# A change to a kernel

A Trainium2 kernel in Tile. Each change is traced through the code before it is run; then its result is given, and at the end why.

## The inputs

From the reference program:

~~~python
D_MODEL = 1024
BATCH = 1
SEQ = 2048
DEPTH = 2
N_MIXERS = 2
EPS = 1e-6
SSM_EXPAND = 2
SSM_D_INNER = SSM_EXPAND * D_MODEL
SSM_HEAD_DIM = 64
SSM_HEADS = SSM_D_INNER // SSM_HEAD_DIM
SSM_GROUPS = 8
SSM_HEADS_PER_GROUP = SSM_HEADS // SSM_GROUPS
SSM_STATE = 128
SSM_CONV = 4
SSM_CHUNK = 128
SSM_BC_DIM = SSM_GROUPS * SSM_STATE
SSM_CONV_DIM = SSM_D_INNER + 2 * SSM_BC_DIM
SSM_IN_DIM = SSM_D_INNER + SSM_CONV_DIM + SSM_HEADS
ATT_HEAD_DIM = 64
ATT_Q_HEADS = D_MODEL // ATT_HEAD_DIM
ATT_KV_HEADS = 4
ATT_GQA = ATT_Q_HEADS // ATT_KV_HEADS
ATT_WIDTH = ATT_Q_HEADS * ATT_HEAD_DIM
ATT_KV_WIDTH = ATT_KV_HEADS * ATT_HEAD_DIM
ATT_IN_DIM = 2 * ATT_WIDTH + 2 * ATT_KV_WIDTH
WINDOW = 128
ATT_BLOCK = 128
ROPE_THETA = 500000.0
ROPE_DIM = ATT_HEAD_DIM // 4
N_SSM_LAYERS = (DEPTH + 1) // 2
N_ATT_LAYERS = DEPTH // 2
kernel_name = "hybrid_ssd_swa_sink_trunk"
_drawn_inputs = setup_inputs
def setup_inputs(seed: int = 0) -> dict:
    key = jax.random.key(seed)
    ks = jax.random.split(key, 16)
    f32 = jnp.float32
    nS, nA = N_SSM_LAYERS, N_ATT_LAYERS
    x = jax.random.normal(ks[0], (BATCH, SEQ, D_MODEL), f32)
    positions = jnp.broadcast_to(jnp.arange(SEQ, dtype=jnp.int32), (BATCH, SEQ))
    pre_norm = 1.0 + 0.1 * jax.random.normal(ks[1], (DEPTH, D_MODEL), f32)
    post_norm = 1.0 + 0.1 * jax.random.normal(ks[2], (DEPTH, D_MODEL), f32)
    ssm_w_in = jax.random.normal(ks[3], (nS, D_MODEL, SSM_IN_DIM), f32) * D_MODEL ** -0.5
    ssm_conv_w = jax.random.normal(ks[4], (nS, SSM_CONV, SSM_CONV_DIM), f32) * SSM_CONV ** -0.5
    ssm_conv_b = 0.02 * jax.random.normal(ks[5], (nS, SSM_CONV_DIM), f32)
    dt0 = jnp.exp(jax.random.uniform(ks[6], (nS, SSM_HEADS), f32)
                  * (np.log(0.1) - np.log(0.001)) + np.log(0.001)).astype(f32)
    ssm_dt_bias = dt0 + jnp.log(-jnp.expm1(-dt0))
    ssm_a_log = jnp.log(jax.random.uniform(ks[7], (nS, SSM_HEADS), f32, 1.0, 16.0))
    ssm_d = 1.0 + 0.1 * jax.random.normal(ks[8], (nS, SSM_HEADS), f32)
    ssm_gate_norm = 1.0 + 0.1 * jax.random.normal(ks[9], (nS, SSM_D_INNER), f32)
    ssm_w_out = jax.random.normal(ks[10], (nS, SSM_D_INNER, D_MODEL), f32) * SSM_D_INNER ** -0.5
    att_w_in = jax.random.normal(ks[11], (nA, D_MODEL, ATT_IN_DIM), f32) * D_MODEL ** -0.5
    att_sinks = 0.5 * jax.random.normal(ks[12], (nA, ATT_Q_HEADS), f32)
    att_w_out = jax.random.normal(ks[13], (nA, ATT_WIDTH, D_MODEL), f32) * ATT_WIDTH ** -0.5
    return {"x": x, "positions": positions, "pre_norm": pre_norm, "post_norm": post_norm,
            "ssm_w_in": ssm_w_in, "ssm_conv_w": ssm_conv_w, "ssm_conv_b": ssm_conv_b,
            "ssm_dt_bias": ssm_dt_bias, "ssm_a_log": ssm_a_log, "ssm_d": ssm_d,
            "ssm_gate_norm": ssm_gate_norm, "ssm_w_out": ssm_w_out,
            "att_w_in": att_w_in, "att_sinks": att_sinks, "att_w_out": att_w_out}
def setup_inputs(seed=0):
    import zlib
    import numpy as np
    out = dict(_drawn_inputs(seed))
    spreads = {}
    factors = {'att_sinks': 8.0}
    for name, (base, spread) in spreads.items():
        noise = np.random.default_rng([zlib.crc32(name.encode()), seed]).standard_normal(out[name].shape)
        drawn = base * np.exp(spread * noise) if base else spread * noise
        out[name] = __import__('jax').numpy.asarray(drawn.astype(out[name].dtype))
    for name, factor in factors.items():
        out[name] = (out[name] * factor).astype(out[name].dtype)
    return out
~~~

## The kernel

This version passes the check below. Parts that the changes do not touch are left out, as marked.

~~~python
import math
from contextlib import ExitStack
import numpy as np
import concourse.bass as bass
import concourse.tile as tile
from concourse import mybir
from concourse._compat import with_exitstack
from concourse.masks import make_identity
F32 = mybir.dt.float32
F32R = mybir.dt.float32r
I32 = mybir.dt.int32
U32 = mybir.dt.uint32
# ... lines 13 to 17 left out
P = 128
T = 2048
D = 1024
KD = D // P
DI = 2048
NG = 8
NH = 32
BLK = 512
EPS = 1e-6
# ... lines 27 to 33 left out
def drain(g):
    for _ in g:
        pass
def interleave(main, cost, side, n_side):
    done, at = 0, 0.0
    for w in main:
        at += w
        want = min(n_side, int(at * n_side / cost))
        while done < want:
            next(side, None)
            done += 1
    drain(side)
class Trunk:
    def __init__(self, tc, io, out):
        self.tc = tc
        self.nc = tc.nc
        self.io = io
        self.out = out
    def consts(self, pool):
        nc = self.nc
        self.ident = pool.tile([P, P], F32, name="ident")
        make_identity(nc, self.ident)
        self.identr = pool.tile([P, P], F32R, name="identr")
        nc.vector.tensor_copy(self.identr, self.ident)
        self.ones = pool.tile([P, P], F32, name="ones")
        nc.gpsimd.memset(self.ones, 1.0)
        self.triu = pool.tile([P, P], F32, name="triu")
        nc.gpsimd.affine_select(self.triu, self.ones, pattern=[[1, P]], compare_op=ALU.is_ge,
# ... lines 62 to 64 left out
    def rsqrt(self, out, ss, scale, eps, eng_scale=None):
        nc = self.nc
        nc.vector.tensor_scalar(out, ss, scale, eps, ALU.mult, ALU.add)
        nc.gpsimd.tensor_tensor(out, out, self.mhalf, ALU.pow)
    def mm3(self, ps, sh, sl, mh, ml, first, last):
        nc = self.nc
        nc.tensor.matmul(ps, sh, mh, start=first, stop=False)
        nc.tensor.matmul(ps, sh, ml, start=False, stop=False)
        nc.tensor.matmul(ps, sl, mh, start=False, stop=last)
    def prep(self, src, b, wn, hs, rss=None):
        nc = self.nc
# ... lines 76 to 98 stand in the diff
                nc.vector.tensor_tensor(lv, pt, hv.bitcast(F32), ALU.subtract)
            yield 3.0
    def split_w(self, src, cols):
        nc = self.nc
        kt = src.shape[0] // P
        raw = self.wp.tile([P, kt, cols], F32, tag="wr", name="wraw")
        nc.sync.dma_start(raw, src.rearrange("(k p) c -> p k c", p=P))
        hi = self.wp.tile([P, kt, cols], F32R, tag="wh", name="whi")
        nc.scalar.activation(hi, raw, AF.Copy)
        lo = self.wp.tile([P, kt, cols], F32R, tag="wl", name="wlo")
        nc.gpsimd.tensor_tensor(lo, raw, hi.bitcast(F32), ALU.subtract)
        return hi, lo
    def rope_tables(self, wp):
        nc = self.nc
        NT = T // P
        pi = wp.tile([NT, P], I32, name="posi")
        nc.sync.dma_start(pi, self.io["positions"][0].rearrange("(i p) -> i p", p=P))
        pf = wp.tile([NT, P], F32, name="posf")
        nc.vector.tensor_copy(pf, pi)
        pt = self.tp.tile([P, NT], F32, tag="tr", name="pt")
        nc.tensor.transpose(pt, pf, self.ident[0:NT, 0:NT])
        ang = wp.tile([P, NT, 8], F32, name="ang")
        for j in range(8):
            nc.vector.tensor_scalar(ang[:, :, j], pt, float(np.float32(500000.0 ** (-j / 8.0))), None, ALU.mult)
# ... lines 123 to 125 left out
        nc.vector.tensor_scalar(n, n, magic, None, ALU.add)
        nc.vector.tensor_scalar(n, n, magic, None, ALU.subtract)
        nh = wp.tile([P, NT, 8], F32, name="rnh")
        nc.vector.tensor_scalar(nh, n, 1.0 / 4096, None, ALU.mult)
        nc.vector.tensor_scalar(nh, nh, magic, None, ALU.add)
        nc.vector.tensor_scalar(nh, nh, magic, None, ALU.subtract)
        nc.vector.tensor_scalar(nh, nh, 4096.0, None, ALU.mult)
        nc.vector.tensor_tensor(n, n, nh, ALU.subtract)
        left, parts = 2 * math.pi, []
        for bits in (9, 21):
            c = math.floor(left * 2.0 ** bits) / 2.0 ** bits
            parts.append(c)
            left -= c
        parts.append(float(np.float32(left)))
        for c in parts:
            for m in (nh, n):
                nc.vector.scalar_tensor_tensor(ang, m, -c, ang, ALU.mult, ALU.add)
# ... lines 143 to 147 left out
        nc.vector.tensor_scalar(n, n, -1.0, math.pi / 2, ALU.mult, ALU.add)
        nc.scalar.activation(self.cs2[:, :, 0:8], n, AF.Sin)
        nc.vector.tensor_copy(self.cs2[:, :, 8:16], self.cs2[:, :, 0:8])
        nc.scalar.activation(self.junk[:, 0:8], n[:, 0, :], AF.Tanh)
    def out_load(self, pool, tag, w_out, k0, scale):
        nc = self.nc
        hi = pool.tile([P, 4, D], F32R, tag=tag, name="oh")
# ... lines 155 to 161 stand in the diff
            nc.vector.scalar_tensor_tensor(lo[:, j, :], raw, sc, hi[:, j, :].bitcast(F32), ALU.mult, ALU.subtract)
        return hi, lo
    def out_piece(self, st, ws, src, i, k0, nk, kt, gated):
        nc = self.nc
        ts = slice(i * P, (i + 1) * P)
        yr = self.wp.tile([P, nk, P], F32, tag="wr", name="yr")
        nc.sync.dma_start(yr, src[k0 * P:(k0 + nk) * P, ts].rearrange("(k p) t -> p k t", p=P))
        yh = self.wp.tile([P, nk, P], F32R, tag="wh", name="yh")
        nc.scalar.activation(yh, yr, AF.Copy)
        yl = self.wp.tile([P, nk, P], F32R, tag="wl", name="yl")
        nc.gpsimd.tensor_tensor(yl, yr, yh.bitcast(F32), ALU.subtract)
        if gated:
# ... lines 174 to 180 stand in the diff
        for k in range(nk):
            hi, lo = ws[(k0 + k) // 4]
            j = (k0 + k) % 4
            for m, (y, w) in enumerate(((yh, hi), (yh, lo), (yl, hi))):
                for h in range(2):
                    nc.tensor.matmul(st["u"][h], y[:, k, :], w[:, j, 512 * h:512 * h + 512],
                                     start=k0 + k == 0 and m == 0, stop=k0 + k == kt - 1 and m == 2)
            yield 1.3
    def out_finish(self, st, i, xin, xout, pw, gated, rs=None):
        nc = self.nc
# ... lines 191 to 197 stand in the diff
            nc.scalar.activation(self.junk[:, 512 * h:512 * h + 512], st["u"][h], AF.Square, accum_out=s2[:, h:h + 1])
        q = small("q")
        nc.vector.tensor_tensor(q, s2[:, 0:1], s2[:, 1:2], ALU.add)
# ... lines 201 to 209 stand in the diff
            nc.vector.tensor_tensor(q, q, r1, ALU.mult)
            self.rsqrt(s, q, 1.0 / D, EPS)
# ... lines 212 to 218 stand in the diff
            nc.vector.tensor_tensor(xt[:, hs], v[:, hs], xt[:, hs], ALU.add)
            nc.sync.dma_start(xout[ts, hs], xt[:, hs])
        if rs is not None:
            ss = small("ss")
            nc.scalar.activation(self.junk, xt, AF.Square, accum_out=ss)
            self.rsqrt(rs, ss, 1.0 / D, EPS)
    def att(self, ctx, x1, oT, wn, rs1, hs0, wout, sts):
        nc, io = self.nc, self.io
        w_in = io["att_w_in"][0]
        KO, VO, GO = QW, QW + KVW, QW + 2 * KVW
        if True:
            wp = self.pool(ctx, "c_w", 2)
            cp = self.pool(ctx, "c_c")
            ap = self.pool(ctx, "c_a", 2)
            cpp = self.pool(ctx, "c_p", 1, space=PSUM)
            nsink = cp.tile([P, 16], F32, name="nsink")
            nc.sync.dma_start(nsink, io["att_sinks"][0].partition_broadcast(P))
            nc.vector.tensor_scalar(nsink, nsink, -1.0, None, ALU.mult)
            tril = cp.tile([P, P], F32, name="tril")
            nc.gpsimd.affine_select(tril, self.ones, pattern=[[-1, P]], compare_op=ALU.is_ge,
                                    fill=0.0, base=0, channel_multiplier=1)
            mprev = cp.tile([P, P], F32, name="mprev")
            nc.vector.tensor_tensor(mprev, self.ones, self.triu, ALU.subtract)
            tmask = tril.bitcast(U32).unsqueeze(1).to_broadcast([P, 2, P])
            ksave = [cp.tile([P, 2, P], F32R, name=f"ksave{n}") for n in range(4)]
            vsave = [cp.tile([P, 64], F32, name=f"vsave{n}") for n in range(4)]
            NS = 64
            S = [dict() for _ in range(NS)]
            gates = {}
            hss = {}
            def load_qkv(kv):
                ws = []
                for k in range(KD):
                    raw = wp.tile([P, 384], F32, tag="qr", name="qr", bufs=4)
                    rows = slice(k * P, (k + 1) * P)
                    nc.sync.dma_start(raw[:, 0:256], w_in[rows, 256 * kv:256 * kv + 256])
                    nc.sync.dma_start(raw[:, 256:320], w_in[rows, KO + 64 * kv:KO + 64 * kv + 64])
                    nc.sync.dma_start(raw[:, 320:384], w_in[rows, VO + 64 * kv:VO + 64 * kv + 64])
                    hi = wp.tile([P, 384], F32R, tag="qh", name="qh", bufs=10)
                    nc.scalar.activation(hi, raw, AF.Copy)
                    lo = wp.tile([P, 384], F32R, tag="ql", name="ql", bufs=10)
                    nc.gpsimd.tensor_tensor(lo, raw, hi.bitcast(F32), ALU.subtract)
# ... lines 261 to 268 left out
                    ps = self.pp.tile([P, BLK], F32, tag="pj", name="ps")
# ... lines 270 to 274 left out
            def proj(n, ws, hs):
                hf, kv, i = n // 32, n // 8 % 4, n % 8
                hi, lo = hs[i // 4]
                sl = slice((i % 4) * P, (i % 4) * P + P)
                ps = self.pp.tile([P, 6, 64], F32, tag="pj", name="ps")
# ... lines 280 to 306 left out
            def stage_a(n):
                hf, kv, i = n // 32, n // 8 % 4, n % 8
                qs, ks = S[n]["qs"], S[n]["ks"]
                tq = self.tp.tile([P, 4, P], F32, tag="tr", name="tq")
# ... lines 311 to 314 left out
                tk = self.pp.tile([P, 2, P], F32, tag="pj", name="tk")
# ... lines 316 to 331 left out
            def stage_b(n):
                hf, kv, i = n // 32, n // 8 % 4, n % 8
                first = hf == 0 and i == 0
# ... lines 335 to 358 left out
                for r in range(4):
                    nc.scalar.activation(s[:, r, :], s[:, r, :], AF.Exp, bias=nm[:, r:r + 1], scale=0.125,
                                         accum_out=ds[:, r:r + 1])
# ... lines 362 to 365 left out
            def stage_c(n):
                hf, kv, i = n // 32, n // 8 % 4, n % 8
                p = S[n]["p"]
                tt = self.tp.tile([P, 4, P], F32, tag="tr", name="tt")
                for r in range(4):
                    nc.tensor.transpose(tt[:, r, :], p[:, r, :], self.ident)
                pc = ap.tile([P, 4, P], F32, tag="pc", name="pc")
                nc.vector.tensor_tensor(pc, tt, self.triu.unsqueeze(1).to_broadcast([P, 4, P]), ALU.mult)
                pp = None
                if not (hf == 0 and i == 0):
                    pp = ap.tile([P, 4, P], F32, tag="pp", name="pp")
                    nc.vector.tensor_tensor(pp, tt, mprev.unsqueeze(1).to_broadcast([P, 4, P]), ALU.mult)
                S[n].update(pc=pc, pp=pp)
            def stage_d(n):
                hf, kv, i = n // 32, n // 8 % 4, n % 8
                pc, pp, vt = S[n]["pc"], S[n]["pp"], S[n]["vt"]
                ot = cpp.tile([P, 2, P], F32, tag="o", name="ot")
                vp = None
                if pp is not None:
                    vp = S[n - 1]["vt"] if i else vsave[kv]
                pv = pc.rearrange("p (a e) i -> p e a i", e=2)
                for e in range(2):
                    nc.tensor.matmul(ot[64 * e:64 * e + 64], vt, pv[:, e], start=True, stop=pp is None)
                if pp is not None:
                    pv = pp.rearrange("p (a e) i -> p e a i", e=2)
# ... lines 391 to 400 left out
                if i % 2 == 1:
                    t0 = (8 * hf + i - 1) * P
                    nc.sync.dma_start(
                        oT[256 * kv:256 * kv + 256, t0:t0 + 2 * P].rearrange("(a p) t -> p a t", p=P), og)
            def lagged(f, n):
                if 0 <= n < NS:
                    f(n)
            gate = iter(())
            head = iter(())
            hs = hs0
            for n in range(NS + 3):
# ... lines 412 to 420 stand in the diff
                        ws = load_qkv(kv)
                    if i % 4 == 0:
                        drain(gate)
# ... lines 424 to 434 stand in the diff
                    def heads():
                        for j in range(2):
                            yield from self.out_piece(sts[j], wout, oT, j, 0, 4, KD, False)
                    head = heads()
                def part(last=False):
                    next(pr, None)
                    next(gate, None)
                    next(head, None)
                    if n % 4 != 3:
                        next(gate, None) if not last else None
# ... lines 445 to 459 stand in the diff
        def bcast(ap, n, name):
            t = pool.tile([P, n], F32, name=name)
            nc.sync.dma_start(t, ap.partition_broadcast(P))
            return t
        self.abc = bcast(io["ssm_a_log"][0], NH, "abc")
        nc.scalar.activation(self.abc, self.abc, AF.Exp)
        nc.vector.tensor_scalar(self.abc, self.abc, -1.0, None, ALU.mult)
        self.dtb = bcast(io["ssm_dt_bias"][0], NH, "dtb")
        d = bcast(io["ssm_d"][0], NH, "dall")
        self.dch = pool.tile([P, NH // 2], F32, name="dch")
        d2 = d.rearrange("p (t two) -> p t two", two=2)
        nc.vector.tensor_copy(self.dch[0:64], d2[0:64, :, 0])
# ... lines 472 to 478 stand in the diff
        pt = self.tp.tile([P, P], F32, tag="tr", name="pt")
        nc.tensor.transpose(pt, rw, self.ident)
        nc.vector.tensor_scalar(self.cw.rearrange("p k t -> p (k t)"), pt, 0.5, None, ALU.mult)
        pt = self.tp.tile([P, 32], F32, tag="tr", name="pt")
        nc.tensor.transpose(pt, rb, self.ident[0:32, 0:32])
        nc.vector.tensor_scalar(self.cb, pt, 0.5, None, ALU.mult)
        nc.sync.dma_start(rg, io["ssm_gate_norm"][0].rearrange("(t p) -> t p", p=P))
        pt = self.tp.tile([P, 16], F32, tag="tr", name="pt")
        nc.tensor.transpose(pt, rg, self.ident[0:16, 0:16])
        nc.vector.tensor_scalar(self.gn, pt, 0.5, None, ALU.mult)
        self.halo = pool.tile([P, 32, 3], F32, name="halo")
        self.hsave = [pool.tile([P, 256], F32, name=f"hsave{g}") for g in range(NG)]
    def dt_proj(self, pool, hs, tabs, atd):
        nc, io = self.nc, self.io
        raw = self.wp.tile([P, KD, NH], F32, tag="wr", name="dtraw")
        nc.sync.dma_start(raw, io["ssm_w_in"][0][:, DTOFF:DTOFF + NH].rearrange("(k p) c -> p k c", p=P))
        ws = self.wp.tile([P, KD, 2, NH], F32R, tag="wh", name="dtw")
        nc.scalar.activation(ws[:, :, 0, :], raw, AF.Copy)
        nc.gpsimd.tensor_tensor(ws[:, :, 1, :], raw, ws[:, :, 0, :].bitcast(F32), ALU.subtract)
        tps = self.tp.tile([P, 8, 2, NH], F32, tag="tr", name="tps")
        for s in range(2):
            ps = self.pp.tile([2 * NH, BLK], F32, tag="pj", name="ps")
            for k in range(KD):
# ... lines 502 to 513 stand in the diff
        vf = tmp[:, 0, :]
        u = tmp[:, 1, :]
        nc.scalar.activation(u, vf, AF.Abs)
        nc.scalar.activation(u, u, AF.Exp, scale=-1.0)
        s = tmp[:, 2, :]
        nc.vector.tensor_scalar(s, u, 2.0, None, ALU.add)
        yield
        nc.vector.reciprocal(s, s)
        yield
        nc.vector.tensor_tensor(s, s, u, ALU.mult)
        q = tmp[:, 3, :]
# ... lines 525 to 528 left out
        for c in cs[1:]:
            yield
            nc.vector.scalar_tensor_tensor(r, r, c, q, ALU.add, ALU.mult)
        nc.vector.scalar_tensor_tensor(r, r, 2.0, s, ALU.add, ALU.mult)
        yield "tables"
        dt = pool.tile([P, 8, NH], F32, tag="dt", name="dt", bufs=1)
        dtf = dt.rearrange("p c h -> p (c h)")
        nc.vector.scalar_tensor_tensor(dtf, vf, 0.0, r, ALU.max, ALU.add)
        a = v
        nc.vector.tensor_tensor(a, dt, self.abc.unsqueeze(1).to_broadcast([P, 8, NH]), ALU.mult)
        acp = self.pp.tile([P, 256], F32, tag="pj", name="acp")
        nc.tensor.matmul(acp, self.triu, vf, start=True, stop=True)
        acs = pool.tile([P, 8, NH], F32, tag="acs", name="acs", bufs=1)
        acsf = acs.rearrange("p c h -> p (c h)")
        nc.vector.tensor_copy(acsf, acp)
        tot = self.pp.tile([P, 256], F32, tag="pj", name="tot")
        nc.tensor.matmul(tot, self.ones, vf, start=True, stop=True)
        cd = pool.tile([P, 8, NH], F32, tag="cd", name="cd", bufs=1)
        nc.scalar.activation(cd.rearrange("p c h -> p (c h)"), tot, AF.Exp)
        w2 = pool.tile([P, 8, NH], F32, tag="w2", name="w2", bufs=1)
        w2f = w2.rearrange("p c h -> p (c h)")
        nc.vector.tensor_tensor(w2f, tot, acsf, ALU.subtract)
# ... lines 551 to 566 stand in the diff
                "x0": (XOFF + 2 * g * P, 2 * g), "x1": (XOFF + (2 * g + 1) * P, 2 * g + 1),
                "z0": (2 * g * P, None), "z1": ((2 * g + 1) * P, None)}
        order = [(n, s) for n in plan for s in range(2)]
# ... lines 570 to 579 stand in the diff
                yield from preps[1]
            col, ct = plan[name]
# ... lines 582 to 595 stand in the diff
                nc.vector.scalar_tensor_tensor(zz, zz, 1.0, ps, ALU.add, ALU.mult)
                res[name, s] = zz
                continue
            raw = ap.tile([P, 3 + BLK], F32, tag="raw", name="raw", bufs=2)
            if hf == 0 and s == 0:
                nc.vector.memset(raw[:, 0:3], 0.0)
            else:
                nc.vector.tensor_copy(raw[:, 0:3], self.halo[:, ct, :])
            nc.scalar.activation(raw[:, 3:3 + BLK], ps, AF.Copy)
            if not (hf == 1 and s == 1):
                nc.vector.tensor_copy(self.halo[:, ct, :], raw[:, BLK:BLK + 3])
            acc = ap.tile([P, BLK], F32, tag="cacc", name="acc", bufs=2)
            nc.scalar.activation(acc, ps, AF.Identity, bias=self.cb[:, ct:ct + 1],
                                 scale=self.cw[:, 3, ct:ct + 1])
            for j in range(3):
                nc.vector.scalar_tensor_tensor(acc, raw[:, j:j + BLK], self.cw[:, j, ct:ct + 1],
                                               acc, ALU.mult, ALU.add)
            sx = ap.tile([P, BLK], F32, tag=name, name="sx", bufs=4 if name in ("B", "C") else 3)
            nc.scalar.activation(sx, acc, AF.Tanh)
            nc.vector.scalar_tensor_tensor(sx, sx, 1.0, acc, ALU.add, ALU.mult)
            res[name, s] = sx
    def ssm_scan(self, sp, yp, tabs, hf, g, res, yT):
        nc = self.nc
        dt, acs, cd, w2, atd = (tabs[k] for k in ("dt", "acs", "cd", "w2", "atd"))
        hprev = self.hsave[g] if hf else None
# ... lines 621 to 627 stand in the diff
        def stage1(c):
            ab = abs_[c]
# ... lines 630 to 636 stand in the diff
            nc.tensor.matmul(pt[:, 3, :], Bt[:, sl], Ct[:, sl], start=True, stop=True)
            xv = pt[:, 0:2, :].rearrange("p a (h d) -> p (a h) d", d=64)
# ... lines 639 to 649 stand in the diff
            for r in range(4):
                nc.scalar.activation(dec[:, r, :], ab[:, r, :], AF.Relu, scale=-1.0,
                                     bias=acs[:, c, 4 * g + r:4 * g + r + 1])
            ce = None
            if not (hf == 0 and c == 0):
                ce = ab
                nc.scalar.activation(ce, ab, AF.Exp)
# ... lines 657 to 669 stand in the diff
            elif not (hf == 1 and c == 7):
                hb = cd[:, c, 4 * g:4 * g + 4].unsqueeze(2).to_broadcast([P, 4, 64])
                hd = sp.tile([P, 4, 64], F32, tag="hd", name="hd", bufs=1)
                nc.gpsimd.tensor_tensor(hd, hprev.rearrange("p (h d) -> p h d", d=64), hb, ALU.mult)
                nc.vector.tensor_tensor(hn, hd.rearrange("p h d -> p (h d)"), sps, ALU.add)
            yt = yp.tile([P, 2, P], F32, tag="y", name="yt", bufs=2)
            for pr in range(2):
                for e in range(2):
                    r = 2 * pr + e
                    nc.tensor.matmul(yt[64 * e:64 * e + 64, pr, :], xd[:, r, :], dec[:, r, :],
                                     start=True, stop=ce is None)
                if ce is not None:
                    for e in range(2):
                        r = 2 * pr + e
                        nc.tensor.matmul(yt[64 * e:64 * e + 64, pr, :], hprev[:, 64 * r:64 * r + 64], ce[:, r, :],
                                         start=False, stop=True)
            for pr in range(2):
                xx = res[f"x{pr}", s]
                yv = ysb[:, pr, (o % 2) * P:(o % 2) * P + P]
                nc.vector.scalar_tensor_tensor(yv, xx[:, sl], self.dch[:, 2 * g + pr:2 * g + pr + 1],
                                               yt[:, pr, :], ALU.mult, ALU.add)
                nc.gpsimd.tensor_tensor(yv, yv, res[f"z{pr}", s][:, sl], ALU.mult)
            return hn
        load(0)
        load(1)
        st = stage1(0)
        yield
        for c in range(8):
# ... lines 698 to 708 stand in the diff
                nc.sync.dma_start(
                    yT[2 * g * P:(2 * g + 2) * P, t0:t0 + 2 * P].rearrange("(a p) t -> p a t", p=P), ysb)
            yield
    def pool(self, ctx, name, bufs=1, **kw):
        return ctx.enter_context(self.tc.tile_pool(name=name, bufs=bufs, reuse_waits="tile", **kw))
    def bcast(self, pool, ap, **kw):
        t = pool.tile([P, D], F32, name="bc", **kw)
        self.nc.sync.dma_start(t, ap.partition_broadcast(P))
        return t
    def run(self, ctx):
        tc, nc, io = self.tc, self.nc, self.io
        dp = ctx.enter_context(tc.tile_pool(name="scratch", bufs=1, space=DRAM))
        yT = dp.tile([DI, T], F32, name="yT")
        x1 = dp.tile([T, D], F32, name="x1")
        atds = [dp.tile([64, 512], F32, name=f"atd{hf}") for hf in range(2)]
        oT = dp.tile([D, T], F32, name="oT")
# ... lines 725 to 731 stand in the diff
        self.tp = self.pool(ctx, "tp", 1, space=PSUM)
        self.consts(cp)
        self.junk = cp.tile([P, D], mybir.dt.bfloat16, name="junk")
# ... lines 735 to 771 stand in the diff
        wn = self.bcast(cp, io["pre_norm"][1], tag="wn")
        rs1 = cp.tile([P, T // P], F32, name="rs1")
        hs = []
        with ExitStack() as bctx:
            bp = self.pool(bctx, "b_w", 4)
            bc = self.pool(bctx, "b_c")
            ws += [self.out_load(bp, "bw", w_out, 8 + 4 * j, scale) for j in range(2)]
            pw = self.bcast(bc, io["post_norm"][0])
            for i in range(T // P):
                if i > 1:
# ... lines 782 to 788 stand in the diff
                if i == 2:
                    self.rope_tables(bc)
        ws, sts = [], [dict() for _ in range(T // P)]
        with ExitStack() as cctx:
            self.att(cctx, x1, oT, wn, rs1, hs, ws, sts)
        with ExitStack() as dctx:
            dc = self.pool(dctx, "d_c")
            pw = self.bcast(dc, io["post_norm"][1])
            for i in range(T // P):
                for k0 in (0, 4):
                    if i < 2 and k0 == 0:
                        continue
                    drain(self.out_piece(sts[i], ws, oT, i, k0, 4, KD, False))
                self.out_finish(sts[i], i, x1, self.out, pw, False)
def trunk(tc, io, out):
    t = Trunk(tc, io, out)
    with ExitStack() as ctx:
        t.run(ctx)
_INS = ["x", "positions", "pre_norm", "post_norm", "ssm_w_in", "ssm_conv_w", "ssm_conv_b", "ssm_dt_bias",
        "ssm_a_log", "ssm_d", "ssm_gate_norm", "ssm_w_out", "att_w_in", "att_sinks", "att_w_out"]
def kernel(**inputs):
# ... lines 810 to 812 left out
    arrays, io = {}, {}
    for name in _INS:
        a = np.ascontiguousarray(inputs[name])
        arrays[f"in_{name}"] = a
        io[name] = nc.dram_tensor(f"in_{name}", a.shape, mybir.dt.from_np(a.dtype), kind="ExternalInput").ap()
    out = nc.dram_tensor("out_x", (1, T, D), F32, kind="ExternalOutput").ap()
    with tile.TileContext(nc) as tc:
        trunk(tc, io, out[0])
    r = run_bass_kernel_spmd(nc, [arrays], core_ids=[0])
    return r.results[0]["out_x"]
~~~

## The check

Each version is built for the chip and then run in the instruction-level simulator with its race detector on. The run must end, and the outputs must be finite and agree with the reference within bounds. A version can fail by a data race, a semaphore race, a deadlock, NaN or inf, wrong values, a read of memory that it has not written, or a refusal by the build. The simulator fills memory that was never written with NaN and refuses most reads of bytes that still belong to an earlier tile. Tile gives a tile its slot at its first write; tiles of one tag take their slots in the order in which the code first writes them, while other ready work may be reordered; a deadlock over slots is found when the kernel is built. The race detector takes semaphore waits and drains, with what follows from them, as order. Queue order serves between TensorE's matmuls and transposes, except in the row-tile case below; on another engine it does not order a compute instruction's write after an earlier compute instruction's read, whatever the distance. It also counts as data races, when nothing orders them, two engines on one PSUM bank and 32-partition quadrant, reads included; two matmuls from different row tiles of one tiling mode into one bank and quadrant; and two Pool instructions in which different Q7 cores both read or both write the same 16 partitions, the cores being counted from each operand's start partition. A wait on an engine's compute instruction covers its earlier compute instructions. Most reads of SBUF or PSUM bytes last written under another tensor's name are refused, padding included.

## Change 1, to the kernel above

~~~diff
--- before.py
+++ after.py
@@ -76,23 +76,39 @@
         hi = self.big.tile([P, KD, BLK], F32R, tag="big", name="hi")
         lo = self.big.tile([P, KD, BLK], F32R, tag="big", name="lo")
         hs.append((hi, lo))
-        for i in range(BLK // P):
-            xt = self.px.tile([P, D], F32, tag="px", name="xt", bufs=3)
-            nc.sync.dma_start(xt, src[b * BLK + i * P:b * BLK + (i + 1) * P, :])
-            xn = self.px.tile([P, D], F32, tag="pn", name="xn")
-            if rss is None:
-                ss = self.px.tile([P, 1], F32, tag="pss", name="ss")
-                nc.scalar.activation(self.junk, xt, AF.Square, accum_out=ss)
-                rs = self.px.tile([P, 1], F32, tag="prs", name="rs")
-                self.rsqrt(rs, ss, 1.0 / D, EPS)
-            else:
-                rs = rss[:, 4 * b + i:4 * b + i + 1]
-            nc.vector.scalar_tensor_tensor(xn, xt, rs, wn, ALU.mult, ALU.mult)
+        n = BLK // P
+        xts, rs = [], []
+        def load(i):
+            if i < n:
+                xt = self.px.tile([P, D], F32, tag="px", name="xt")
+                nc.sync.dma_start(xt, src[b * BLK + i * P:b * BLK + (i + 1) * P, :])
+                xts.append(xt)
+        def stats(i):
+            if i >= n:
+                return
+            if rss is not None:
+                rs.append(rss[:, 4 * b + i:4 * b + i + 1])
+                return
+            ss = self.sm.tile([P, 1], F32, tag="pss", name="ss", bufs=4)
+            nc.scalar.activation(self.junk, xts[i], AF.Square, accum_out=ss)
+            rs.append(self.sm.tile([P, 1], F32, tag="prs", name="rs", bufs=4))
+            self.rsqrt(rs[i], ss, 1.0 / D, EPS)
+        load(0)
+        wn = wn() if callable(wn) else wn
+        load(1)
+        load(2)
+        yield 0.0
+        stats(0)
+        for i in range(n):
+            load(i + 3)
+            stats(i + 1)
+            xt = xts[i]
+            nc.vector.scalar_tensor_tensor(xt, xt, rs[i], wn, ALU.mult, ALU.mult)
             for h in range(2):
                 pool = self.pp if h else self.tp
                 pt = pool.tile([P, 4, P], F32, tag="pj" if h else "tr", name="pt")
                 for k in range(4):
-                    nc.tensor.transpose(pt[:, k, :], xn[:, (4 * h + k) * P:(4 * h + k + 1) * P], self.ident)
+                    nc.tensor.transpose(pt[:, k, :], xt[:, (4 * h + k) * P:(4 * h + k + 1) * P], self.ident)
                 hv = hi[:, 4 * h:4 * h + 4, i * P:(i + 1) * P]
                 lv = lo[:, 4 * h:4 * h + 4, i * P:(i + 1) * P]
                 nc.scalar.activation(hv, pt, AF.Copy)
@@ -155,7 +171,7 @@
         lo = pool.tile([P, 4, D], F32R, tag=tag, name="ol")
         for j in range(4):
             k = k0 + j
-            raw = self.px.tile([P, D], F32, tag="px", name="oraw", bufs=3)
+            raw = self.px.tile([P, D], F32, tag="px", name="oraw")
             nc.sync.dma_start(raw, w_out[k * P:(k + 1) * P, :])
             sc = scale(k)
             nc.scalar.activation(hi[:, j, :], raw, AF.Copy, scale=sc)
@@ -174,7 +190,9 @@
             nc.scalar.activation(yr, yr, AF.Square, scale=0.5)
             red = self.sm.tile([P, P], F32, tag="red", name="red", bufs=3)
             nc.vector.reduce_sum(red, yr.rearrange("p k t -> p t k"), axis=AX.X)
-            st.setdefault("red", []).append(red)
+            if "red" in st:
+                nc.vector.tensor_tensor(red, red, st["red"], ALU.add)
+            st["red"] = red
         yield 0.0
         if k0 == 0:
             st["u"] = [self.pp.tile([P, 512], F32, tag="pj", name="u") for _ in range(2)]
@@ -191,7 +209,7 @@
         ts = slice(i * P, (i + 1) * P)
         def small(name):
             return self.sm.tile([P, 1], F32, tag=name, name=name, bufs=2)
-        xt = self.px.tile([P, D], F32, tag="px", name="xt", bufs=3)
+        xt = self.px.tile([P, D], F32, tag="px", name="xt")
         nc.sync.dma_start(xt, xin[ts, :])
         s2 = self.sm.tile([P, 2], F32, tag="s2", name="s2", bufs=2)
         for h in range(2):
@@ -201,9 +219,7 @@
         s = small("s")
         if gated:
             sy = self.tp.tile([P, 1], F32, tag="tr", name="sy")
-            n = len(st["red"])
-            for j, red in enumerate(st["red"]):
-                nc.tensor.matmul(sy, red, self.ones[:, 0:1], start=j == 0, stop=j == n - 1)
+            nc.tensor.matmul(sy, st["red"], self.ones[:, 0:1], start=True, stop=True)
             r1 = small("r1")
             self.rsqrt(r1, sy, 1.0 / DI, EPS)
             nc.vector.tensor_tensor(q, q, r1, ALU.mult)
@@ -212,7 +228,7 @@
             nc.vector.tensor_tensor(s, s, r1, ALU.mult)
         else:
             self.rsqrt(s, q, 1.0 / D, EPS)
-        v = self.px.tile([P, D], F32, tag="pn", name="v")
+        v = self.px.tile([P, D], F32, tag="px", name="v")
         for h in range(2):
             hs = slice(512 * h, 512 * h + 512)
             nc.vector.scalar_tensor_tensor(v[:, hs], st["u"][h], s, pw[:, hs], ALU.mult, ALU.mult)
@@ -412,9 +428,18 @@
                 pr = iter(())
                 if n < NS:
                     hf, kv, i = n // 32, n // 8 % 4, n % 8
+                    if n == 28:
+                        hs2 = []
+                        pre = self.prep(x1, 2, wn, hs2, rs1)
+                        next(pre)
+                    if 28 <= n < 32:
+                        next(pre)
                     if n == 32:
-                        hs = []
-                        drain(self.prep(x1, 2, wn, hs, rs1))
+                        drain(pre)
+                        hs = hs2
+                    if n % 32 == 0:
+                        pre = self.prep(x1, 2 * hf + 1, wn, hs, rs1)
+                        next(pre)
                     if i == 0:
                         wg = [self.split_w(w_in[:, GO + 256 * kv + P * c:GO + 256 * kv + P * c + P], P)
                               for c in range(2)]
@@ -424,11 +449,10 @@
                         gate = gate_mm(kv, i // 4, hs, wg)
                         if n % 32 == 0:
                             drain(gate)
-                            pre = self.prep(x1, 2 * hf + 1, wn, hs, rs1)
                     if n % 32 < 4:
                         next(pre)
                     pr = proj(n, ws, hs)
-                if n == NS - 3:
+                if n == NS - 4:
                     wout.append(self.out_load(self.big, "big", io["att_w_out"][0], 0, lambda k: 0.5))
                 if n == NS:
                     wout.append(self.out_load(self.big, "big", io["att_w_out"][0], 4, lambda k: 0.5))
@@ -445,15 +469,15 @@
                     if last:
                         drain(pr)
                 part()
+                lagged(stage_c, n - 3)
+                lagged(stage_b, n - 2)
                 part()
+                part()
+                lagged(stage_d, n - 3)
                 lagged(stage_a, n - 1)
-                lagged(stage_d, n - 3)
-                part()
                 part(True)
                 if n % 4 == 2:
                     drain(gate)
-                lagged(stage_c, n - 2)
-                lagged(stage_b, n - 1)
             drain(head)
     def ssm_consts(self, pool):
         nc, io = self.nc, self.io
@@ -472,7 +496,7 @@
         nc.vector.tensor_copy(self.dch[64:P], d2[64:P, :, 1])
         self.cw = pool.tile([P, 4, 32], F32, name="cw")
         self.cb = pool.tile([P, 32], F32, name="cb")
-        rows = self.px.tile([P, 8, P], F32, tag="px", name="rows", bufs=3)
+        rows = self.px.tile([P, 8, P], F32, tag="px", name="rows")
         rw, rb, rg = rows[:, 0, :], rows[0:32, 1, :], rows[0:16, 2, :]
         nc.sync.dma_start(rw, io["ssm_conv_w"][0].rearrange("k (t p) -> (k t) p", p=P))
         nc.sync.dma_start(rb, io["ssm_conv_b"][0].rearrange("(t p) -> t p", p=P))
@@ -502,12 +526,12 @@
                 for m, h in enumerate(hs[s]):
                     nc.tensor.matmul(ps, ws[:, k, :, :].rearrange("p a h -> p (a h)"), h[:, k, :],
                                      start=k == 0 and m == 0, stop=k == KD - 1 and m == 1)
-            cm = self.px.tile([P, D], F32, tag="px", name="cm", bufs=3)[0:2 * NH, 0:BLK]
+            cm = self.px.tile([P, D], F32, tag="px", name="cm")[0:2 * NH, 0:BLK]
             nc.vector.tensor_copy(cm, ps)
             for c in range(4):
                 nc.tensor.transpose(tps[:, 4 * s + c, :, :].rearrange("p a h -> p (a h)"),
                                     cm[:, c * P:(c + 1) * P], self.ident[0:2 * NH, 0:2 * NH])
-        tmp = self.px.tile([P, 4, 256], F32, tag="px", name="tmp", bufs=3)
+        tmp = self.px.tile([P, 4, 256], F32, tag="px", name="tmp")
         v = tmp[:, 0, :].rearrange("p (c h) -> p c h", h=NH)
         nc.vector.tensor_tensor(v, tps[:, :, 0, :], self.dtb.unsqueeze(1).to_broadcast([P, 8, NH]), ALU.add)
         nc.vector.tensor_tensor(v, v, tps[:, :, 1, :], ALU.add)
@@ -551,16 +575,16 @@
         nc.vector.tensor_scalar(w2f, w2f, 0.0, None, ALU.min)
         nc.scalar.activation(w2f, w2f, AF.Exp)
         nc.vector.tensor_tensor(w2f, w2f, dtf, ALU.mult)
-        a4 = self.px.tile([P, 4, 64], F32, tag="px", name="a4", bufs=3)
+        a4 = self.px.tile([P, 4, 64], F32, tag="px", name="a4")
         nc.vector.tensor_copy(a4, acs.rearrange("p c (g r) -> p r (c g)", r=4))
         tps = self.pp.tile([64, 4, P], F32, tag="pj", name="tps")
         for r in range(4):
             nc.tensor.transpose(tps[:, r, :], a4[:, r, :], self.ident)
-        at = self.px.tile([P, D], F32, tag="px", name="at", bufs=3)[0:64, 0:512]
+        at = self.px.tile([P, D], F32, tag="px", name="at")[0:64, 0:512]
         nc.vector.tensor_copy(at, tps.rearrange("p r l -> p (r l)"))
         nc.sync.dma_start(atd, at)
         tabs.update(dt=dt, acs=acs, cd=cd, w2=w2, atd=atd)
-    def ssm_proj(self, ap, hs, hf, g, res, preps, dtg):
+    def ssm_proj(self, ap, hs, hf, g, res, preps, dtg, tail, start):
         nc = self.nc
         w_in = self.io["ssm_w_in"][0]
         plan = {"B": (BOFF + g * P, 16 + g), "C": (COFF + g * P, 24 + g),
@@ -570,10 +594,12 @@
         if preps:
             yield from preps[0]
             order[0:4] = [("B", 0), ("C", 0), ("B", 1), ("C", 1)]
+        if tail:
+            order[8:12] = [("z0", 0), ("z1", 0), ("z0", 1), ("z1", 1)]
         ws = {}
         dt_done = False
         for at, (name, s) in enumerate(order):
-            if preps and at < 2:
+            if preps and 0 < at < 2:
                 for _ in range(2):
                     yield next(preps[1])
             if preps and at == 2:
@@ -582,14 +608,20 @@
             if s == 0:
                 ws[name] = self.split_w(w_in[:, col:col + P], P)
             wh, wl = ws[name]
+            if at == 0 and preps:
+                next(preps[1])
             hi, lo = hs[s]
             ps = self.pp.tile([P, BLK], F32, tag="pj", name="ps")
             for k in range(KD):
                 self.mm3(ps, wh[:, k, :], wl[:, k, :], hi[:, k, :], lo[:, k, :], k == 0, k == KD - 1)
                 if k % 2 == 1:
                     yield 1.3
+                    if tail and at > 9:
+                        next(tail, None)
                     if dtg and at > 4 and not dt_done:
                         dt_done = next(dtg, None) == "tables"
+            if start and at == 0:
+                start()
             if ct is None:
                 zz = ap.tile([P, BLK], F32, tag=name, name="zz", bufs=3)
                 nc.scalar.activation(zz, ps, AF.Tanh, scale=0.5)
@@ -621,7 +653,7 @@
         ysb = None
         abs_ = []
         def load(c):
-            ab = sp.tile([P, 4, P], F32, tag="ab", name="ab", bufs=3)
+            ab = sp.tile([P, 4, P], F32, tag="ab", name="ab")
             j = c * 8 + g
             nc.sync.dma_start(ab.rearrange("p r l -> p (r l)"), atd[j].partition_broadcast(P))
             abs_.append(ab)
@@ -630,7 +662,7 @@
             s, o = divmod(c, 4)
             sl = slice(o * P, (o + 1) * P)
             x0, x1, Bt, Ct = (res[n, s] for n in ("x0", "x1", "B", "C"))
-            pt = self.tp.tile([P, 4, P], F32, tag="tr", name="pt")
+            pt = (self.pp if c % 2 else self.tp).tile([P, 4, P], F32, tag="pj" if c % 2 else "tr", name="pt")
             nc.tensor.transpose(pt[:, 0, :], x0[:, sl], self.ident)
             nc.tensor.transpose(pt[:, 1, :], x1[:, sl], self.ident)
             nc.tensor.transpose(pt[:, 2, :], Bt[:, sl], self.ident)
@@ -639,11 +671,18 @@
             xd = sp.tile([P, 4, 64], F32, tag="xd", name="xd")
             hb = dt[:, c, 4 * g:4 * g + 4].unsqueeze(2).to_broadcast([P, 4, 64])
             nc.vector.tensor_tensor(xd, xv, hb, ALU.mult)
-            xw = sp.tile([P, 4, 64], F32, tag="xw", name="xw")
+            xw = sp.tile([P, 4, 64], F32, tag="xw", name="xw", bufs=1)
             hb = w2[:, c, 4 * g:4 * g + 4].unsqueeze(2).to_broadcast([P, 4, 64])
             nc.vector.tensor_tensor(xw, xv, hb, ALU.mult)
-            bt = sp.tile([P, P], F32, tag="bt", name="bt")
-            nc.scalar.activation(bt, pt[:, 2, :], AF.Copy)
+            xf = xw.rearrange("p h d -> p (h d)")
+            xh = sp.tile([P, 256], F32R, tag="xh", name="xh")
+            nc.scalar.activation(xh, xf, AF.Copy)
+            xl = sp.tile([P, 256], F32R, tag="xl", name="xl")
+            nc.gpsimd.tensor_tensor(xl, xf, xh.bitcast(F32), ALU.subtract)
+            bh = sp.tile([P, P], F32R, tag="bh", name="bh")
+            nc.scalar.activation(bh, pt[:, 2, :], AF.Copy)
+            bl = sp.tile([P, P], F32R, tag="bl", name="bl")
+            nc.vector.tensor_tensor(bl, pt[:, 2, :], bh.bitcast(F32), ALU.subtract)
             cbm = sp.tile([P, P], F32, tag="cbm", name="cbm")
             nc.vector.tensor_tensor(cbm, pt[:, 3, :], self.triu, ALU.mult)
             dec = sp.tile([P, 4, P], F32, tag="dec", name="dec")
@@ -657,13 +696,13 @@
                 nc.gpsimd.tensor_tensor(ce, ce, Ct[:, sl].unsqueeze(1).to_broadcast([P, 4, P]), ALU.mult)
             nc.scalar.activation(dec, dec, AF.Exp, scale=-1.0)
             nc.vector.tensor_tensor(dec, dec, cbm.unsqueeze(1).to_broadcast([P, 4, P]), ALU.mult)
-            return xd, xw, bt, dec, ce
+            return xd, (bh, bl, xh, xl), dec, ce
         def stage2(c, st, hprev, ysb):
             s, o = divmod(c, 4)
             sl = slice(o * P, (o + 1) * P)
-            xd, xw, bt, dec, ce = st
+            xd, bx, dec, ce = st
             sps = yp.tile([P, 256], F32, tag="st", name="sps")
-            nc.tensor.matmul(sps, bt, xw.rearrange("p h d -> p (h d)"), start=True, stop=True)
+            self.mm3(sps, *bx, True, True)
             hn = self.hsave[g] if (hf == 0 and c == 7) else sp.tile([P, 256], F32, tag="hst", name="hn")
             if hprev is None:
                 nc.vector.tensor_copy(hn, sps)
@@ -698,11 +737,11 @@
             s, o = divmod(c, 4)
             if o % 2 == 0:
                 ysb = sp.tile([P, 2, 2 * P], F32, tag="ysb", name="ysb")
-            if c < 6:
-                load(c + 2)
             nxt = stage1(c + 1) if c < 7 else None
             yield
             hprev = stage2(c, st, hprev, ysb)
+            if c < 6:
+                load(c + 2)
             st = nxt
             if o % 2 == 1:
                 t0 = (8 * hf + c - 1) * P
@@ -725,7 +764,7 @@
         x = io["x"][0]
         cp = self.pool(ctx, "consts")
         self.big = self.pool(ctx, "big", 4)
-        self.px = self.pool(ctx, "px", 2)
+        self.px = self.pool(ctx, "px", 5)
         self.wp = self.pool(ctx, "wp", 2)
         self.sm = self.pool(ctx, "sm", 2)
         self.pp = self.pool(ctx, "pp", 4, space=PSUM)
@@ -735,37 +774,48 @@
         self.gn = cp.tile([P, 16], F32, name="gn")
         self.cs2 = cp.tile([P, T // P, 16], F32, name="cs2")
         self.sn2 = cp.tile([P, T // P, 16], F32, name="sn2")
-        wn = self.bcast(cp, io["pre_norm"][0], tag="wn")
         with ExitStack() as actx:
             ac = self.pool(actx, "a_c")
             ap = self.pool(actx, "a_a", 2)
             sp = self.pool(actx, "a_s", 2)
             yp = self.pool(actx, "a_p", 1, space=PSUM)
             side = iter(())
+            def wn():
+                return self.bcast(cp, io["pre_norm"][0], tag="wn")
+            w_out = io["ssm_w_out"][0]
+            sts = [dict() for _ in range(T // P)]
+            ws, hnext = [], []
+            pieces = [self.out_piece(sts[i], ws, yT, i, 0, 8, 16, True) for i in range(2)]
+            def scale(k):
+                return self.gn[:, k:k + 1]
+            def first():
+                next(pieces[0])
+                yield
+                ws.append(self.out_load(self.big, "big", w_out, 0, scale))
             for hf in range(2):
-                hs, tabs = [], {}
+                tabs = {}
+                hs, hnext = hnext, []
                 for g in range(NG):
                     res = {}
-                    preps, dtg = None, None
+                    preps, dtg, tail = None, None, None
                     if g == 0:
-                        preps = [self.prep(x, 2 * hf + s, wn, hs) for s in range(2)]
+                        preps = [self.prep(x, s, wn, hs) if hf == 0 and s == 0 else iter(()) if s == 0
+                                 else self.prep(x, 2 * hf + s, wn, hs) for s in range(2)]
                         dtg = self.dt_proj(ac, hs, tabs, atds[hf])
                     if hf == 0 and g == 0:
                         drain(preps[0])
-                        self.ssm_consts(ac)
-                    interleave(self.ssm_proj(ap, hs, hf, g, res, preps, dtg), 58 if g else 46, side, 17)
+                    start = (lambda: self.ssm_consts(ac)) if hf == 0 and g == 0 else None
+                    if g == NG - 1:
+                        tail = self.prep(x, 2, wn, hnext) if hf == 0 else first()
+                    interleave(self.ssm_proj(ap, hs, hf, g, res, preps, dtg, tail, start), 58 if g else 46, side, 17)
                     if dtg:
                         drain(dtg)
+                    if tail:
+                        drain(tail)
                     side = self.ssm_scan(sp, yp, tabs, hf, g, res, yT)
-            w_out = io["ssm_w_out"][0]
-            scale = lambda k: self.gn[:, k:k + 1]
-            sts = [dict() for _ in range(T // P)]
-            ws = []
             def head():
-                pieces = [self.out_piece(sts[i], ws, yT, i, 0, 8, 16, True) for i in range(2)]
-                for j in range(2):
-                    next(pieces[j])
-                    ws.append(self.out_load(self.big, "big", w_out, 4 * j, scale))
+                next(pieces[1])
+                ws.append(self.out_load(self.big, "big", w_out, 4, scale))
                 for p in pieces:
                     yield from p
             interleave(head(), 13, side, 17)
@@ -782,7 +832,7 @@
                     drain(self.out_piece(sts[i], ws, yT, i, 0, 8, 16, True))
                 tail = self.out_piece(sts[i], ws, yT, i, 8, 8, 16, True)
                 if i == T // P - 1:
-                    interleave(tail, 10, self.prep(x1, 0, wn, hs, rs1), 4)
+                    interleave(tail, 10, self.prep(x1, 0, wn, hs, rs1), 5)
                 else:
                     drain(tail)
                 self.out_finish(sts[i], i, x, x1, pw, True, rs1[:, i:i + 1])
~~~

### Trace

1. Hunks, in order.
- `prep`: rows are normalised in place in tag `px`, loaded three ahead. `pss`/`prs` move to pool `sm` with 4 bufs. `wn` may be a function. There is a new first `yield 0.0`.
- `out_load`, `out_finish`, `ssm_consts` and `dt_proj` lose `bufs=3`; `v` moves to `px`.
- `out_piece`: `red` becomes a running sum, and `sy` one matmul.
- `att`: prep 2 starts at n=28, `wout` at NS-4, and stages b, c are reordered.
- `ssm_proj`: `tail` and `start` are added, and the z order changes for the last group.
- `ssm_scan`: `ab` has 2 bufs and `load(c + 2)` comes after stage2. `pt` goes to pool `pp`, tag `pj`, on odd c. The state matmul becomes `mm3` on F32R splits.
- `run`: `px` has 5 bufs. Pieces are created early, `first()` is added, `hnext` carries over halves, and the count 4 becomes 5.

2. `prep` yields. `yield 3.0` stands in the `for i` body, so there were 4 yields and now there are 5. In `att`, n=0 takes one plus one, and n=1..3 one each: block 3 is written at n=3, before `hs[1]` is read at n=4. In `ssm_proj`, at=0 takes the 0.0 yield, at=1 two blocks, and at=2 the rest, before `hi, lo = hs[1]`. The counts agree.

3. `px` with 5 slots. Before block i, loads up to i+3 exist: at most 4 live tiles. `ssm_consts` comes at at=0, when three are live; `rows` is the fourth and its readers follow at once. No cycle. In-place `xt` is read by the transposes after the vector write, which Tile orders.

4. `wn()` is called by each of the four x preps, tag `wn` in a one-slot pool. Prep 0 is drained before prep 1 starts, and prep 1 ends at at=2 before the tail prep. Each old copy has only earlier readers. Later `wn` is a tile, taken by the `else` arm.

5. `big`, 4 slots. At hf=0, g=7 the order is z0/0, z1/0, z0/1, z1/1. `tail and at > 9` starts prep 2 once `hs[0]` has had its last matmul at at=9. At hf=1 prep 3 takes the old `hs[1]` slots. In `att` at n=28, `hs[0]` was last read by proj 27 and by the gate drained at n=26. Closed.

6. `wp`, 2 slots. In `first()` at at=10, k=1, `yh` wants z0's `wh` slot, which z0/1 still reads for k=2..7. Can that lock? Those matmuls need only `wh`, `wl`, `hs[1]` and a `ps` already held; none needs `yh`. They go ahead, the slot frees, and no `split_w` follows. Piece 1 later takes z1's slot.

7. `start()` after the at=0 matmuls: `cb`, `cw` and `halo` are written before the `acc` activation reads them. `abc` and `dtb` are first used once at > 4. `gn` is written long before `first()` scales with it.

8. Space in phase a, per partition in bytes: consts about 10400, big 65536, px 20480, wp 24576, sm about 2112, a_c 13760, a_a 49216, a_s 25600 (ab 4096, xd 2048, xw 1024, xh and xl 4096, bh and bl 2048, cbm 1024, dec 4096, hd 1024, hst 2048, ysb 4096). The sum is about 211680 against about 212,800. It fits narrowly; the line that makes `mhalf` is left out and taken as 32 bytes.

9. Operands. `mm3(sps, bh, bl, xh, xl)`: all F32R, K=128, output 256 columns, one bank. `xl` is made by Pool from SBUF only; `bl` is on Vector with one PSUM input. Legal.

10. PSUM: pp 4 + tp 1 + y 2 + st 1 = 8 banks. The new claim on `pp` is `pt = (self.pp if c % 2 else self.tp).tile(...)`. Who else holds `pj` while the scan runs? In the projection loops, only one `ps` at a time plus short uses. In `head()`, each piece runs `st["u"] = [self.pp.tile(...) for _ in range(2)]` and keeps both tiles until `out_finish`. Two pieces hold 2 × 2 = 4 slots: all of `pj`. So the question is whether the last odd chunk's `pt` is written before piece 1's `u`.

11. Run `interleave(head(), 13, side, 17)`. The side is the scan for hf=1, g=7, not yet started. Its next #1 is stage1(0); #2+2c is stage1(c+1); #3+2c is stage2(c). So stage1(7) is next #14.
- Head first runs `next(pieces[1])` up to its 0.0 yield, outside the count, then `out_load`.
- Piece 0 takes 2 slots and yields 1.3 eight times. At the first, int(1.3·17/13)=1; at the fourth, int(6.8)=6; at the eighth, at=10.4 gives int(13.6)=13. The side has then done stage2(5).
- Main resumes inside piece 1: it creates its two `u` tiles and issues k=0 matmuls into them, then yields. at=11.7 gives int(15.3)=15, so nexts #14 and #15 follow.
- #14 is stage1(7): c=7 is odd, so `pt` is a fifth `pj` tile behind four live ones. Chunks 1, 3 and 5 came at #2, #6 and #10, with slots free.

12. Can a `u` slot free without `pt` of chunk 7? `u` of tile 0 is released by `out_finish(sts[0], ...)`, whose readers need the k0=8 piece. That piece reads `ws[2]` and `ws[3]`, loaded into `b_w` by `ws += [self.out_load(bp, "bw", ...)]`. `b_w` is 4 × 16384 = 65536 bytes, while only about 1.2 KB lies outside the phase a pools. It must lie over `a_c`, `a_a` and `a_s`. Stacked from the same base, its first slot covers all of `a_c`, where `dt`, `w2` and `acs` sit. stage1(7) reads `dt[:, c, ...]`, `w2[:, c, ...]` and `acs[:, c, ...]`, so these tiles are not released before it. Other ready work being reordered does not help, since same-tag tiles are first written in code order and piece 1's `u` comes first.
The cycle: `pt`(7) waits for `u`(0), which waits for `out_finish(0)`, then `ws[2]`, then the release of phase a memory, then stage1(7), then `pt`(7). Before the change every `pt` was in `tp`, outside this cycle.

13. Remaining places. `red` sum: the old `red` is read by the add, and 3 slots cover two pieces plus one new. `load(c+2)` with 2 `ab` slots: `ce` is `ab` of chunk c, last read in stage2(c), and the load comes after it. In `att`, c(n-3) follows b(n-3) of the previous trip, and d follows c; some ring depths there stand in left-out lines. No finding.

14. Weighing: space is tight but fits by the sum. The slot cycle over the four `pj` banks depends on fixed code order, not on timing, so it is met on every schedule while the kernel is built. The forecast is a deadlock over PSUM slots between the last scan chunk's `pt` and the four held `u` tiles.

Verdict before the run: it deadlocks (chance of passing: 5 in 100).

### Result

The version deadlocked.

~~~text
DeadlockException: Deadlock detected!
Tile oraw_14530 (needed by I-14531, InstDMACopy from kernel.py::175) is waiting for a slot of tag 'px' of pool 'px' (bufs=5); all of that tag's slots are held by oraw_14508, oraw_14512, oraw_14516, oraw_14520, oraw_14526.
Tile pt_14383 (needed by I-14384, InstMatmult from kernel.py::666) is waiting for a slot of tag 'pj' of pool 'pp' (bufs=4); all of that tag's slots are held by u_13980, u_13981, u_14374, u_14375.
Tile yh_14720 (needed by I-14721, InstActivation from kernel.py::186) is waiting for a slot of tag 'wh' of pool 'wp' (bufs=2); all of that tag's slots are held by yh_14546, yh_14633.
Tile yr_14903 (needed by I-14904, InstDMACopy from kernel.py::184) is waiting for a slot of tag 'wr' of pool 'wp' (bufs=2); all of that tag's slots are held by yr_14718, yr_14777.
If the tiles on a line above must be live at the same time, raise bufs= for their tag or give some of them another tag.
  line 869, in kernel: with tile.TileContext(nc) as tc:
~~~

## Trying a fix

Steps 11 and 12 found this fault: pt_14383 is chunk 7's `pt`, refused tag 'pj' by u_13980, u_13981, u_14374 and u_14375. The px, wh and wr waits stand behind it. The repair keeps chunk 7's `pt` off `pj`; even `c` already uses `tp`.

~~~diff
--- before.py
+++ after.py
@@ -663,5 +663,6 @@
             sl = slice(o * P, (o + 1) * P)
             x0, x1, Bt, Ct = (res[n, s] for n in ("x0", "x1", "B", "C"))
-            pt = (self.pp if c % 2 else self.tp).tile([P, 4, P], F32, tag="pj" if c % 2 else "tr", name="pt")
+            odd = c % 2 == 1 and c < 7
+            pt = (self.pp if odd else self.tp).tile([P, 4, P], F32, tag="pj" if odd else "tr", name="pt")
             nc.tensor.transpose(pt[:, 0, :], x0[:, sl], self.ident)
             nc.tensor.transpose(pt[:, 1, :], x1[:, sl], self.ident)
~~~

Chunk 7 now follows chunk 6 in the `tr` slot, whose readers need no `u` tile. Chunk 5 comes at side step 10, while only piece 0 holds two `pj` slots, so the cycle is gone and no memory is added. The build may still meet a fault that this one hid, in the attention rings whose lines are left out or in the narrow space total. Those risks look moderate, since the reordered stages keep their distances. Chance of passing: 77 in 100.

The patched version passed the check.

The pass, not made on a chip, confirms that keeping chunk 7's `pt` off `pj` breaks the cycle. The patch cures the fault for the check. It gives up the alternation for chunk 7 in all sixteen scans, though only the last meets held `u` tiles. "Keep their distances" is inexact: stages b and c each run one trip later. The forecast named left-out attention lines as a risk; this pass met no fault there.

## Why change 1 failed

The deciding rule, stated with the check, is that tiles of one tag are first written in code order, so reordering other ready work cannot let a late `pt` pass earlier `u` tiles. Before the change every `pt` of the scan used `tp`, tag `tr`, where no piece holds an accumulator. The link through the memory of `b_w` remains likely; the message does not name it.

On a chip. The build stops while the instructions are being ordered, so no program exists and nothing reaches a chip.

The trace in hindsight. The forecast was right, by the real cause. Step 11 decided it, with the hand run of `interleave`. In step 12 the link from `ws[2]` to phase-a memory rested on a guess about how pools are stacked; the message is consistent with it, since it shows `oraw` waiting for a `px` slot, but it names neither `b_w` nor a tile of the phase-a pools. Step 6 and step 10 agree with the code. Step 8 took `mhalf` at an assumed size; the patched version, with the same SBUF tiles, passed, so its doubt about space is settled. Step 13 left some ring depths in `att` to unprinted lines, and that pass settles them for the check. One clause of step 7 is false: `ssm_consts` only allocates `halo` and does not write it, and the `acc` activation does not read it. `halo` is first written from `raw` after the projection, and the next `s` of the same channels reads it, so the forecast is unaffected.

To carry over. When a short-lived tile is moved to a tag that long-held tiles share, such as PSUM accumulators, run the interleaving by hand to its last trip and count the tiles already holding slots. Then ask whether their release depends on the code that needs the moved tile.
